# A change to a kernel

A Trainium2 kernel in Tile. Each change is traced through the code before it is run; then its result is given, and at the end why.

## The inputs

From the reference program:

~~~python
D_MODEL = 1024
BATCH = 1
SEQ = 256
DEPTH = 2
HEAD_DIM = 64
HEADS_A = 8
HEADS_B = 8
HEADS_C = 8
WIDTH = HEADS_A * HEAD_DIM
N_BRANCH = 3
ROPE_DIM = HEAD_DIM // 4
ROPE_THETA = 500000.0
MOBA_BLOCK = 256
MOBA_TOPK = 3
MOBA_Q_CHUNK = 32
IDX_HEADS = 8
IDX_DIM = 64
DSA_TOPK_MAX = 256
Q_BLOCK = 128
RMS_EPS = 1e-6
SECTION_SIZES = (
    WIDTH, WIDTH, WIDTH, WIDTH,
    WIDTH, WIDTH, WIDTH, WIDTH,
    WIDTH, WIDTH, WIDTH, WIDTH,
    IDX_HEADS * IDX_DIM, IDX_DIM, IDX_HEADS,
    HEADS_C,
    N_BRANCH * D_MODEL,
)
D_IN = sum(SECTION_SIZES)
SPLIT_POINTS = tuple(int(v) for v in np.cumsum(SECTION_SIZES)[:-1])
kernel_name = "hybrid_moba_dsa_fox_gated_trunk"
_drawn_inputs = setup_inputs
def setup_inputs(seed: int = 0) -> dict:
    key = jax.random.key(seed)
    ks = jax.random.split(key, 8)
    x = jax.random.normal(ks[0], (BATCH, SEQ, D_MODEL), jnp.float32)
    norm_gain = 1.0 + 0.05 * jax.random.normal(ks[1], (DEPTH, D_MODEL), jnp.float32)
    w_in = jax.random.normal(ks[2], (DEPTH, D_MODEL, D_IN), jnp.float32) * D_MODEL ** -0.5
    forget_bias = 3.0 + 0.5 * jax.random.normal(ks[3], (DEPTH, HEADS_C), jnp.float32)
    w_branch = jax.random.normal(ks[4], (DEPTH, N_BRANCH, WIDTH, D_MODEL), jnp.float32) * WIDTH ** -0.5
    w_out = jax.random.normal(ks[5], (DEPTH, D_MODEL, D_MODEL), jnp.float32) * (0.5 * D_MODEL ** -0.5)
    final_gain = 1.0 + 0.05 * jax.random.normal(ks[6], (D_MODEL,), jnp.float32)
    return {"x": x, "norm_gain": norm_gain, "w_in": w_in, "forget_bias": forget_bias,
            "w_branch": w_branch, "w_out": w_out, "final_gain": final_gain}
def setup_inputs(seed=0):
    import zlib
    import numpy as np
    out = dict(_drawn_inputs(seed))
    spreads = {}
    factors = {'norm_gain': 4.025}
    for name, (base, spread) in spreads.items():
        noise = np.random.default_rng([zlib.crc32(name.encode()), seed]).standard_normal(out[name].shape)
        drawn = base * np.exp(spread * noise) if base else spread * noise
        out[name] = __import__('jax').numpy.asarray(drawn.astype(out[name].dtype))
    for name, factor in factors.items():
        out[name] = (out[name] * factor).astype(out[name].dtype)
    return out
~~~

## The kernel

This version passes the check below. Parts that the changes do not touch are left out, as marked.

~~~python
from contextlib import ExitStack
import numpy as np
import concourse.bass as bass
import concourse.tile as tile
from concourse import mybir
from concourse._compat import with_exitstack
F32 = mybir.dt.float32
F32R = mybir.dt.float32r
AF = mybir.ActivationFunctionType
ALU = mybir.AluOpType
L = 2
S = 256
D = 1024
DIN = 9808
W = 512
KC = D // 128
EPS = 1e-6
MASKED = 1e30
FLOOR = -3.0e38
TAKEN = -3.3e38
COL = dict(qa=0, ka=512, va=1024, ga=1536, qb=2048, kb=2560, vb=3072, gb=3584,
           qc=4096, kc=4608, vc=5120, gc=5632, qi=6144, ki=6656, mg=6736)
NR = {"a": 0, "b": 1, "c": 2}
C_ID, C_UT, C_MASK, C_ROPE, C_TOK, C_FB, C_END = 0, 128, 256, 512, 1024, 1088, 1152
ATANH = (2.0, 0.666663146821, 0.400249102795, 0.279606027472, 0.281783350867)
SWAP = list(range(8, 16)) + list(range(0, 8)) + list(range(16, 32))
R_RING = 6
R_RAW = 4
MOVING = {("V", 0): 192, ("V", 1): 256, ("C", 0): 192, ("C", 1): 320, ("O", 0): 192, ("O", 1): 320}
TAIL = {"ACT": 95.0, "DVE": 85.0, "POOL": 0.0, "PE": 0.0, "SP": 0.0}
STEP = 24.0
SPLIT_LEAD = 2.0
MARGIN = 200.0
QK_MARGIN = 1000.0
WARM = 12
MTH = 8
NC1 = 4
LAND = 1200.0
X1_KEY = -94.7
NORM_KEY = (-50, -46)
W_KEY = (-50, 0.5)
PARTS = ((0, 1), (1, 2), (2, 4), (4, 8))
NB1 = 2
UNIT_ORDER = ((6, 1), (3, 1), (3, 2), (2, 1), (1, 2), (1, 1))
EARLY = 1.5
HT_KEY = (-50, 0.5)
BANKS = ("proj", "s", "t", "o")
def constants(forget_bias):
    c = np.zeros((128, C_END), np.float32)
    i = np.arange(128)
    c[:, C_ID:C_ID + 128] = np.eye(128)
    c[:, C_UT:C_UT + 128] = i[:, None] <= i[None, :]
    diag = np.where(i[None, :] <= i[:, None], 0.0, MASKED)
    c[:, C_MASK + 128:C_MASK + 256] = diag
    inv = np.power(np.float32(500000.0), -np.arange(0, 16, 2, dtype=np.float32) / np.float32(16))
    ang = np.arange(S, dtype=np.float32)[None, :] * inv.astype(np.float32)[:, None]
    cos, sin = np.cos(ang).astype(np.float32), np.sin(ang).astype(np.float32)
    ct = np.ones((128, S), np.float32)
    st = np.zeros((128, S), np.float32)
    for b in (0, 64):
        ct[b:b + 8] = cos
        ct[b + 8:b + 16] = cos
        st[b:b + 8] = -sin
        st[b + 8:b + 16] = sin
    c[:, C_ROPE:C_ROPE + 256] = ct
    c[:, C_ROPE + 256:C_ROPE + 512] = st
    for t in range(2):
        cs, sn = cos[:, t * 128:(t + 1) * 128].T, sin[:, t * 128:(t + 1) * 128].T
        c[:, C_TOK + 16 * t:C_TOK + 16 * t + 16] = np.concatenate([cs, cs], 1)
        c[:, C_TOK + 32 + 16 * t:C_TOK + 48 + 16 * t] = np.concatenate([-sn, sn], 1)
    c[:, C_FB:C_FB + 8 * L] = forget_bias.reshape(1, 8 * L)
    return c
SHIFT = {
    22: -4, 23: -6, 25: -1.5, 28: -2, 29: -4, 32: -1, 34: -1, 35: -4.5, 47: -0.5, 71: -4, 72: -4.5, 82: -4, 90: -4,
    91: -4, 100: -8, 224: -4, 226: -6, 231: -6, 274: -2.5, 315: -6, 321: 1, 330: -1, 338: -1, 339: -4, 340: -1,
    341: -3, 342: 0.5, 343: -2.5, 345: -1, 348: -2, 351: 1, 375: -2, 377: -3, 382: -1, 396: 1, 399: -2, 436: 1,
    448: -2, 455: -4, 476: -4, 478: -4, 479: -4, 482: -7.5, 484: -7.5, 487: -4, 490: -1, 492: -2, 499: -3, 520: -1,
    524: -0.5, 525: -1, 528: -6, 533: -3, 536: -2, 541: -4.5, 545: -0.5, 576: -11.5, 578: -1, 581: -0.5, 618: -1,
    632: -2, 641: -1, 652: -2, 653: 2, 654: -4, 661: -2, 681: -0.5, 688: -5, 767: -1, 797: -1, 842: 2, 873: 2,
    883: -1, 885: -1, 887: -1, 888: -1, 898: -2, 961: -1, 964: -1, 967: -2, 974: -2, 1081: -2, 1087: 1, 1142: -2,
    1151: 1, 1175: -1, 1191: -1, 1215: 1, 1224: -2, 1229: -0.5, 1235: -4.5, 1241: -4, 1244: -2, 1290: -5,
    1292: -0.5, 1323: -6, 1327: -6.5, 1342: -2, 1356: 2, 1364: 1, 1368: -2, 1372: -1.5, 1374: -1, 1375: -2,
    1376: -2, 1379: 2, 1380: -2, 1402: -2, 1436: -1, 1451: -0.5, 1466: -1, 1715: 1, 1722: -1, 1726: 2, 1737: -1,
    1738: -7, 1749: 2, 1755: 1, 1763: 1, 1767: -2, 1768: 2, 1781: 2, 1787: -2, 1811: -1, 1816: -2, 1822: 1,
    1830: -1, 1832: 2, 1833: -2, 1835: -1, 1852: -1, 1856: -1, 1881: -0.5, 1953: 1, 1992: -5, 1998: -2, 2000: -2,
    2001: -0.5, 2004: -4, 2006: -4, 2007: -1, 2009: -2, 2013: -1, 2018: -1, 2038: -1, 2039: -8.5, 2040: -6,
    2043: -5, 2044: -8, 2046: -4, 2048: -2, 2049: -0.5, 2050: -1, 2051: -0.5, 2052: 1.5, 2056: -4, 2059: -3.5,
    2082: -4, 2106: -4, 2121: -1.5, 2131: -4, 2140: -2, 2145: -2, 2160: -0.5, 2166: -4, 2210: -2, 2279: 1, 2336: -2,
    2350: 2, 2413: 2, 2475: 2, 2488: -1, 2495: -1, 2594: -2, 2739: -2, 2743: -1, 2744: -2, 2748: 2, 2749: -2,
    2751: -1, 2768: 2, 2789: -2, 2791: 1, 2794: -2.5, 2795: 1, 2804: -5, 2811: 2, 2833: -2, 2837: -1, 2839: -3,
    2842: -2, 2851: -4, 2862: -5, 2876: -4, 2881: -2, 2889: -5, 2890: 2, 2950: -5, 2951: -1, 2954: -3, 2955: -3,
}
CUR = [""]
PLAN_T = [0]
PREV = {}
class Tok:
    def __init__(self):
        self.w, self.r = [], []
class Buf(Tok):
    def __init__(self, tag):
        super().__init__()
        self.tag, self.left, self.slot, self.end = tag, 0, None, 0.0
        self.no, self.last = None, None
# ... lines 104 to 106 left out
class Plan:
    def __init__(self):
        self.ops, self.tags, self.made, self.taken = [], {}, {}, {}
    def tag(self, name, tiles):
        self.tags[name] = [[0.0, t] for t in tiles]
# ... lines 112 to 141 left out
    def seen(d, e):
        if d.eng == e == "PE":
            return d.end
        if d.eng == "SP":
            return d.done + d.lag
        return d.done + (1500.0 if e == "SP" else 200.0 if d.eng == "PE" else 79.0 if e == "POOL" else 33.0)
    def run(self, slack):
        free, last = {"SP": 1700.0}, {}
# ... lines 150 to 225 left out
def t_act(n, ps):
    return (51.0 if ps else 94.0) + n / 1.2
def t_dve(n):
    return 68.0 + n / 0.96
def t_dve2(n):
    return 68.0 + n / 1.92
def t_pool(n):
    return 735.0
def t_mm(n):
    return (0.4414 if n < 512 else 0.4506) * n + 0.35
@with_exitstack
def hybrid_trunk(ctx, tc, x, w_in, w_branch, w_out, final_gain, consts, out):
    nc = tc.nc
    PE, ACT, DVE, POOL = nc.tensor, nc.scalar, nc.vector, nc.gpsimd
    pool = ctx.enter_context(tc.tile_pool(name="sb", bufs=1))
    psum = ctx.enter_context(tc.tile_pool(name="ps", bufs=1, space=bass.MemoryType.PSUM))
    ctx.enter_context(tc.manual_schedule())
    plan = Plan()
    def tag(name, n, shape, dt=F32):
        plan.tag(name, [pool.tile(shape, dt, name=f"{name}{i}") for i in range(n)])
    def ptag(name, n):
        plan.tag(name, [psum.tile([128, 512], F32, name=f"{name}{i}") for i in range(n)])
    def T(b):
        return b.slot[1]
    def pe(fn, cost, reads, writes, key, name="", margin=0.0, touch=()):
        o = plan.op([("PE", cost, fn)], reads, writes, key, 0.0, name, touch)
        o.margin = margin
        return o
    def act(fn, n, ps, reads, writes, key, name="", extra=0.0, touch=(), half=False):
        o = plan.op([("ACT", t_act(n, ps) + extra, fn)], reads, writes, key, 0.0, name, touch)
        o.half = half
    def dve(fn, n, reads, writes, key, name="", cost=None, touch=(), port=False, half=False):
        o = plan.op([("DVE", cost or t_dve(n), fn)], reads, writes, key, 0.0, name, touch)
        o.port, o.half = port, half
    def gps(fn, n, reads, writes, key, name="", cost=None):
        return plan.op([("POOL", cost or t_pool(n), fn)], reads, writes, key, 0.0, name)
    def dma(fn, nbytes, reads, writes, key, name="", lag=1900.0):
        return plan.op([("SP", nbytes / 330.0, fn)], reads, writes, key, lag, name)
    wh = [pool.tile([128, 1152], F32R, name=f"wh{i}") for i in range(R_RING)]
    fz = pool.tile([128, 6, 16], F32, name="fz")
    wl = [pool.tile([128, 1152], F32R, name=f"wl{i}") for i in range(R_RING)]
    ncs = pool.tile([128, 2, 8], F32, name="ncs")
    csum = pool.tile([128, 2, 8], F32, name="csum")
    V = [pool.tile([128, 2, 8, 128], F32R, name=f"v{i}") for i in range(2)]
    qs = [[pool.tile([128, S], F32R, name=f"q{p}{i}") for i in range(3)] for p in "hxy"]
    widx = pool.tile([128, 2, 8], F32, name="widx")
    hTh = pool.tile([128, KC, S], F32R, name="hTh")
    hTl = pool.tile([128, KC, S], F32R, name="hTl")
    og = [[pool.tile([128, 4, S], F32R, name=f"og{i}{p}") for p in "hl"] for i in range(2)]
    NBD = 3
    bd = [[pool.tile([128, 2, S], F32R, name=f"bd{i}{p}") for p in "hl"] for i in range(NBD)]
    pts = [pool.tile([128, 2, 384], F32R, name=f"pt{p}") for p in "hl"]
    cst = pool.tile([128, C_END], F32, name="cst")
    ident = cst[:, C_ID:C_ID + 128]
    ut = cst[:, C_UT:C_UT + 128]
    def causal(n):
        return cst[:, C_ROPE - n:C_ROPE]
    tok_t = [cst[:, C_TOK + 32 * i:C_TOK + 32 * i + 32].rearrange("p (t c) -> p t c", t=2) for i in range(2)]
    rope_t = (cst[:, C_ROPE:C_ROPE + 256], cst[:, C_ROPE + 256:C_ROPE + 512])
    ones = pool.tile([128, 128], F32, name="ones")
    xg = pool.tile([128, D + 128], F32, name="xg")
    gT = xg[:, D:D + L * KC].rearrange("p (l k) -> p l k", l=L)
    xs = [xg, pool.tile([128, D], F32, name="x1")]
    tmp6 = pool.tile([128, 1536], F32, name="tmp6")
    acc = pool.tile([128, KC, S], F32, name="acc")
    isc = pool.tile([128, 384], F32, name="isc")
    selb = pool.tile([128, 384], F32, name="selb")
    wf = pool.tile([128, S], F32, name="wf")
    cT = wf[:, :]
    half = pool.tile([128, 1], F32, name="half")
    small = pool.tile([128, 2, 4], F32, name="small")
    fsum = pool.tile([128, 2, 5], F32, name="fsum")
    kt = pool.tile([128, 2, 80], F32, name="kt")
    k_id, k_rope, k_gT, k_bdz, k_cst, k_wf, k_widx, k_lf, k_cs = (Tok() for _ in range(9))
    k_kt, k_kr = [Tok() for _ in range(2)], Tok()
    k_cT, k_row = Tok(), [Tok() for _ in range(6)]
    k_isc = [Tok() for _ in range(2)]
    k_selb = [Tok() for _ in range(2)]
    k_tmp = [Tok() for _ in range(2)]
    k_sq = [[Tok() for _ in range(5)] for _ in range(2)]
    k_x = [[Tok() for _ in range(2)] for _ in range(2)]
    k_ss = [[Tok() for _ in range(3)] for _ in range(2)]
    k_hT = [[[Tok() for _ in range(KC)] for _ in range(2)] for _ in range(2)]
    k_V = [[[Tok() for _ in range(2)] for _ in range(4)] for _ in range(2)]
    k_og = [[[Tok() for _ in range(4)] for _ in range(2)] for _ in range(2)]
    k_acc = [Tok() for _ in range(KC)]
    tag("raw", R_RAW, [128, 2048])
    plan.tag("wh", wh)
    plan.tag("wl", wl)
    plan.tag("qx", qs[1])
    plan.tag("qy", qs[2])
    plan.tag("qh", qs[0])
    plan.tag("pth", pts[:1])
    plan.tag("ptl", pts[1:])
    plan.tag("bd", bd)
    for nm, n, cols, dt in (("rsh", 2, S, F32), ("rr", 3, S, F32),
                            ("th", 1, S, F32), ("g", 2, S, F32), ("e", 4, 384, F32), ("st", 8, 8, F32),
                            ("fb", 2, 384, F32), ("ot", 2, S, F32), ("t8", 4, 8, F32), ("mth", MTH, S, F32)):
        tag(nm, n, [128, cols], dt)
    kr = pool.tile([128, 2, 2, 16], F32, name="kr")
    ptag("proj", 3)
    ptag("s", 2)
    ptag("t", 2)
    ptag("o", 1)
    chunks, pieces = {}, {}
    def shifted(kind, l):
        at = MOVING[kind, l]
        return [slice((at - base) % 512 // 4, (at - base) % 512 // 4 + 1024) for base in (128, 0)]
    def piece(key, ckey, ap, cshape, sel, shape, k, at=(slice(0, 1024), slice(0, 1024))):
        if key in pieces:
            return pieces[key]
        if ckey not in chunks:
            c = chunks[ckey] = Buf("raw")
            ca, cb = cshape
            def load():
                c.v = T(c)[:, :ca * cb].rearrange("p (a b) -> p a b", a=ca)
                nc.sync.dma_start(c.v, ap)
            dma(load, 512 * ca * cb * (1 if cb >= 128 else 2), [], [c], k - 12, f"dma {ckey}")
        c = chunks[ckey]
        a, b = shape
        p = pieces[key] = (Buf("wh"), Buf("wl"))
        def hi():
            p[0].v = T(p[0])[:, at[0]][:, :a * b].rearrange("p (a b) -> p a b", a=a)
            ACT.activation(p[0].v, sel(c.v), AF.Copy)
        def lo():
            p[1].v = T(p[1])[:, at[1]][:, :a * b].rearrange("p (a b) -> p a b", a=a)
            DVE.tensor_tensor(p[1].v, sel(c.v), p[0].v.bitcast(F32), op=ALU.subtract)
        act(hi, a * b, False, [c], [p[0]], k - SPLIT_LEAD, f"hi {key}")
        dve(lo, a * b, [c, p[0]], [p[1]], k - SPLIT_LEAD, f"lo {key}", port=True)
        return p
    def win_b(l, c0, i, k):
        src = w_in[l][:, c0:c0 + 256].rearrange("(k p) c -> p k c", p=128)
        return piece(("B", l, c0, i), ("B", l, c0), src, [8, 256],
                     lambda r: r[:, :, i * 128:(i + 1) * 128], [8, 128], k)
    def rows_a(kind, w, l, c0, i, k):
        src = w[l][(i // 2) * 512:(i // 2 + 1) * 512, c0:c0 + 512].rearrange("(k p) c -> p k c", p=128)
        a = (i % 2) * 2
        return piece((kind, l, c0, i), (kind, l, c0, i // 2), src, [4, 512], lambda r: r[:, a:a + 2, :], [2, 512], k,
                     shifted("O" if kind == "O" else "V", l))
    def wbr(l, n, j, k):
        src = w_branch[l][n][:, (j // 2) * 256:(j // 2 + 1) * 256].rearrange("(k p) c -> p k c", p=128)
        return piece(("Y", l, n, j // 2), ("Y", l, n, j // 2), src, [4, 256], lambda r: r, [4, 256], k)
    def split_to(hi, lo, src, n, ps, reads, wh, wl, key, scale=None, name=""):
        if scale is None:
            act(lambda: ACT.activation(hi(), src(), AF.Copy), n, ps, reads, [wh], key, name)
            dve(lambda: DVE.tensor_tensor(lo(), src(), hi().bitcast(F32), op=ALU.subtract), n,
                reads + [wh], [wl], key, name, port=not ps)
        else:
            act(lambda: ACT.activation(hi(), src(), AF.Copy, scale=scale), n, ps, reads, [wh], key, name)
            dve(lambda: DVE.scalar_tensor_tensor(lo(), src(), scale, hi().bitcast(F32), op0=ALU.mult,
                                                 op1=ALU.subtract), n, reads + [wh], [wl], key, name, port=not ps)
    def mm_ops(o, terms, cost, writes, key, name, first, last):
        n = len(terms)
        def emit():
            for i, (a, b, _) in enumerate(terms):
                PE.matmul(o(), a(), b(), start=first and i == 0, stop=last and i == n - 1)
        reads = list({id(r): r for t in terms for r in t[2]}.values())
        pe(emit, cost * n, reads, writes, key, name)
    units = [0]
    def unit(name):
        units[0] += 1
        return units[0] - 1
    hT_all = [[t for tl in k_hT[p] for t in tl] for p in range(2)]
    def unit_b(name, get, npart=128):
        u = unit(name)
        p = get(u)
        ps = Buf("proj")
        o = lambda: T(ps)[:npart, :S]
        his = [(lambda k=k: p[0].v[:, k], lambda k=k, h=h: h[:, k], [p[0]] + hT_all[i])
               for k in range(KC) for i, h in enumerate((hTh, hTl))]
        los = [(lambda k=k: p[1].v[:, k], lambda k=k: hTh[:, k], [p[1]] + hT_all[0]) for k in range(KC)]
        g, i, j = [], 0, 0
        for nh, nl in UNIT_ORDER:
            g += his[i:i + nh] + los[j:j + nl]
            i, j = i + nh, j + nl
        n = UNIT_ORDER[0][0]
        for a, b in ((0, n), (n, 12), (12, 18), (18, 24)):
            mm_ops(o, g[a:b], t_mm(256), [ps], u, name, a == 0, b == 24)
        return u, ps
    def unit_a(name, gets, t, ah, al, ra, c=0, n=512):
        u = unit(name)
        ps = Buf("proj")
        o = lambda: T(ps)[:, :n]
        for i in range(4):
            p = gets[i](u)
            g = []
            for k in (2 * i, 2 * i + 1):
                wh = lambda p=p, k=k: p[0].v[:, k % 2, c:c + n]
                g += [(lambda k=k: ah(k, t), wh, [p[0]] + ra[0](k)), (lambda k=k: al(k, t), wh, [p[0]] + ra[1](k))]
            for k in (2 * i, 2 * i + 1):
                wl = lambda p=p, k=k: p[1].v[:, k % 2, c:c + n]
                g += [(lambda k=k: ah(k, t), wl, [p[1]] + ra[0](k))]
            mm_ops(o, g, t_mm(n), [ps], u, name, i == 0, i == 3)
        return u, ps
    def rope(ps, key, np_=128):
        c, s = rope_t
        sh, r = Buf("rsh"), Buf("rr")
        a = lambda: T(ps)[:np_, :S]
        dve(lambda: DVE.stream_shuffle(T(sh)[:np_], a(), SWAP), S, [ps], [sh], key, "rope")
        gps(lambda: POOL.tensor_tensor(T(sh)[:np_], T(sh)[:np_], s[:np_], op=ALU.mult), S, [k_rope], [sh], key, "rope")
        dve(lambda: DVE.tensor_tensor(T(r)[:np_], a(), c[:np_], op=ALU.mult), S, [ps, k_rope], [r], key, "rope")
        gps(lambda: POOL.tensor_tensor(T(r)[:np_], T(r)[:np_], T(sh)[:np_], op=ALU.add), S, [sh], [r], key, "rope")
        return r
    def new_bd():
        b = Buf("bd")
        return b, [[Tok(), Tok(), Tok()] for _ in range(2)]
    HD = D // 2
# ... lines 433 to 447 left out
    def rstd(t, key, early):
        if not early:
            dve(lambda: DVE.scalar_tensor_tensor(small[:, t, 2:3], small[:, t, 0:1], EPS, small[:, t, 1:2], op0=ALU.add,
                                                 op1=ALU.add), 1, [k_ss[t][0], k_ss[t][1]], [k_ss[t][2]], key, "mean", 90.0)
        gps(lambda: POOL.tensor_tensor(small[:, t, 3:4], small[:, t, 2:3], half, op=ALU.pow), 0, [], [k_ss[t][2]],
            key, "rstd", 560.0)
    def scaled(i, src, t, reads, key):
        r = small[:, t, 3:4]
        o = tmp6[:, i * HD:(i + 1) * HD]
        if i == 0:
            act(lambda: ACT.activation(o, src, AF.Copy, scale=r), HD, False, reads + [k_ss[t][2]], [k_tmp[i]], key,
                "norm", 93.0)
        else:
            dve(lambda: DVE.tensor_scalar(o, src, r, None, op0=ALU.mult), HD, reads + [k_ss[t][2]], [k_tmp[i]], key,
                "norm", t_dve2(HD) + 61.0)
        return o
    def norm_to_hT(l, t, key, keys=None):
# ... lines 465 to 481 left out
        for b in range(KC // step):
# ... lines 483 to 485 left out
            def tr(b=b, ps=ps):
                for k in range(step):
                    c = b * step + k
                    PE.transpose(T(ps)[:, k * 128:(k + 1) * 128], tmp6[:, c * 128:(c + 1) * 128], ident)
            pe(tr, 110.0 * step, [k_tmp[b * step // 4], k_id] + parts[b:b + 1], [ps], key, "hT")
            for k in range(step):
                c = b * step + k
                sl = (slice(None), c, slice(t * 128, (t + 1) * 128))
                src = lambda ps=ps, k=k: T(ps)[:, k * 128:(k + 1) * 128]
                g = gT[:, l, c:c + 1]
                act(lambda sl=sl, src=src, g=g: ACT.activation(hTh[sl], src(), AF.Copy, scale=g), 128, True,
                    [ps, k_gT], [k_hT[0][t][c]], key, "hT", 93.0)
            for k in range(step):
                c = b * step + k
                sl = (slice(None), c, slice(t * 128, (t + 1) * 128))
                src = lambda ps=ps, k=k: T(ps)[:, k * 128:(k + 1) * 128]
                g = gT[:, l, c:c + 1]
# ... lines 503 to 519 left out
    def final_mean(t, key):
        s = lambda i: fsum[:, t, i:i + 1]
        dve(lambda: DVE.scalar_tensor_tensor(s(3), s(0), EPS, s(1), op0=ALU.add, op1=ALU.add), 1, k_sq[t][:2], [k_sq[t][3]],
            key, "mean", 90.0)
        return s(3)
    def final_norm(t, out_rows, key, parts):
# ... lines 526 to 534 left out
        A, B, C = slice(0, c), slice(c, e), slice(e, D)
# ... lines 536 to 548 left out
    def gate_rows(heads, writes, key):
        def load():
            for hd in heads:
                j = hd % 6
                nc.sync.dma_start(tmp6[:, j * S:(j + 1) * S], cT[hd::8, :].unsqueeze(1).to_broadcast([16, 8, S]))
        dma(load, 512 * S * len(heads), [k_cT], writes, key, "rows")
    def write_q(src, n_ps, key, scale=None, name="q"):
        q = Buf("qh"), Buf("qx"), Buf("qy")
        up, dn = slice(0, 64), slice(64, 128)
        split_to(lambda: T(q[0]), lambda: T(q[2]), src[0], S, n_ps, [src[1]], q[0], q[2], key, scale, name)
        kx = [Tok(), Tok()]
# ... lines 560 to 567 left out
    def scores(q, k, ktoks, key, margin=MARGIN, shared=False):
# ... lines 569 to 571 left out
        def go():
            qh, x = T(q[0]), [T(q[1]), T(q[2])]
            kh, kl = T(k)
            for o, sl, n in ((T(s0)[:, :256], slice(0, 128), 128), (T(s1), slice(128, 256), 256)):
                PE.matmul(o.rearrange("p (h c) -> p h c", h=2), qh[:, sl], kl[:, :, :n], start=True, stop=False)
                for h in range(2):
                    PE.matmul(o[:, h * n:(h + 1) * n], x[h][:, sl], kh[:, 0 if shared else h, :n], start=False, stop=h == 1)
        pe(go, 811.0, [q[0], q[1], q[2], k] + kx + kt, [s0, s1], key, "qk", margin)
        return s0, s1
    class Pair:
        def __init__(self, mixer, p, vi, oi):
            self.mixer, self.p, self.vi, self.oi = mixer, p, vi, oi
        def ev_q(self, ps, key):
            key -= EARLY
            if self.mixer == "c":
                self.q = write_q((lambda: T(ps)[:, :S], ps), True, key, -0.125)
            else:
                r = rope(ps, key)
                self.q = write_q((lambda: T(r), r), False, key, -0.125)
        def ev_k(self, ps, key):
            self.k, self.kt = new_bd()
            src = ps if self.mixer == "c" else rope(ps, key - EARLY)
            write_bd(src, self.k, self.kt, key - EARLY, self.mixer == "c")
            self.attend(key + 1)
        def ev_g(self, ps, key):
            th = Buf("th")
            g = self.g = Buf("g")
            key -= EARLY
            act(lambda: ACT.activation(T(th), T(ps)[:, :S], AF.Tanh, scale=0.5), S, True, [ps], [th], key, "g")
            dve(lambda: DVE.scalar_tensor_tensor(T(g), T(th), 1.0, T(ps)[:, :S], op0=ALU.add, op1=ALU.mult), S,
                [th, ps], [g], key, "g")
            if hasattr(self, "o"):
                self.gated()
# ... lines 605 to 620 left out
        def attend(self, key):
# ... lines 622 to 640 left out
                    def on_act(t=t, a=a, n=n, e=e, st=st):
                        ACT.activation(T(e)[:, a:a + n], T(e)[:, a:a + n], AF.Copy, scale=T(st)[:, 4 + t:5 + t])
                    def on_dve(t=t, a=a, n=n, e=e, st=st):
                        DVE.tensor_scalar(T(e)[:, a:a + n], T(e)[:, a:a + n], T(st)[:, 4 + t:5 + t], None, op0=ALU.mult)
# ... lines 645 to 650 left out
            for h in range(2):
                ps = Buf("t")
                def tr(h=h, ps=ps):
                    for i in range(3):
                        PE.transpose(T(ps)[:, i * 128:(i + 1) * 128], T(es[h])[:, i * 128:(i + 1) * 128], ident)
                pe(tr, 334.0, ke[h] + [k_id], [ps], key, "pT", MARGIN, touch=[es[h]])
                src = lambda ps=ps: T(ps)[:, :384]
# ... lines 658 to 663 left out
            def av():
                a, b = slice(0, 256), slice(256, 384)
                for h in range(2):
                    hd = 2 * self.p + h
                    ov = T(o)[:, h * S:(h + 1) * S]
                    PE.matmul(ov, v[:, 0, hd], T(ph)[:, h, a], start=h == 0, stop=False)
                    PE.matmul(ov[:, 128:], v[:, 1, hd], T(ph)[:, h, b], start=False, stop=h == 1)
                    PE.matmul(ov[:64, 128:], v[:, 1, hd, :64], T(pl)[:, h, b], start=False, stop=False, skip_group_check=h == 1)
                    PE.matmul(ov[:64], v[:, 0, hd, :64], T(pl)[:, h, a], start=False, stop=h == 1, skip_group_check=h == 1)
            kv = [t for p in k_V[self.vi] for t in p]
            pe(av, 700.0, kv + [ph, pl] + [t for h in kp for t in h], [o], key, "av", MARGIN)
# ... lines 675 to 677 left out
        def gated(self):
# ... lines 679 to 681 left out
            for h in range(2):
                r = slice(64 * h, 64 * h + 64)
                act(lambda r=r, h=h: ACT.activation(T(t)[r], T(o)[64:, h * S:(h + 1) * S], AF.Copy), S, True,
                    [o], [kt[h]], key, "og", touch=[t], half=True)
# ... lines 686 to 693 left out
    def write_bd(src, b, toks, key, ps, shared=False):
        up, dn = slice(0, 64), slice(64, 128)
        if not shared:
            act(lambda: ACT.activation(T(b)[0], T(src)[:, :S].unsqueeze(1).to_broadcast([128, 2, S]), AF.Copy), 2 * S, ps, [src],
# ... lines 698 to 701 left out
        for h, o in enumerate((up, dn)):
            g, x = (0, up) if shared else (h, o)
            s = lambda x=x: T(src)[x, :S]
            hi = lambda x=x, g=g: T(b)[0][x, g]
            lo = lambda o=o, h=h: T(b)[1][o, h]
            if not (shared and h):
                y = dn if x is up else up
                act(lambda hi=hi, y=y, g=g: ACT.activation(T(b)[0][y, g], hi().bitcast(F32), AF.Copy), S, False, [toks[g][0]],
                    [toks[g][1]], key, "bd", touch=[b], half=True)
            dve(lambda hi=hi, lo=lo, s=s: DVE.tensor_tensor(lo(), s(), hi().bitcast(F32), op=ALU.subtract), S,
                [src, k_bdz, toks[g][0]], [toks[h][2]], key, "bd", touch=[b], port=not ps, half=True)
    def index_keys(key):
# ... lines 714 to 719 left out
        ps = Buf("t")
        def tr():
            for t in range(2):
                PE.transpose(T(ps)[:64, t * 128:(t + 1) * 128], kt[:, t, :64], ident)
        pe(tr, 130.0, k_kt + [k_id], [ps], key, "kT", MARGIN)
        b, toks = new_bd()
        write_bd(ps, b, toks, key, True, shared=True)
        return b, toks
    def forget(l, key):
# ... lines 729 to 732 left out
        def pre():
            DVE.tensor_tensor(z, kt[:, :, 72:80], fb, op=ALU.add)
            DVE.scalar_tensor_tensor(na, z, -1.0, z, op0=ALU.mult, op1=ALU.min)
# ... lines 736 to 750 left out
        def cum():
            PE.matmul(T(cs)[:, :16], ut, lf.rearrange("p t c -> p (t c)"), start=True, stop=False)
            PE.matmul(T(cs)[:, 8:16], ones, lf[:, 0], start=False, stop=True)
        pe(cum, 400.0, [k_lf, k_cst], [cs], key + 10, "csum", MARGIN)
        w = lambda: T(cs)[:, :16].rearrange("p (t c) -> p t c", t=2)
# ... lines 756 to 760 left out
        def tr2():
            for t in range(2):
                PE.transpose(T(pt)[:, t * 128:(t + 1) * 128], wf[:, t * 128:(t + 1) * 128], ident)
        pe(tr2, 225.0, [k_rep, k_id], [pt], key + 10, "cT", MARGIN)
        act(lambda: ACT.activation(cT, T(pt)[:, :S], AF.Copy), S, True, [pt], [k_rep, k_cT], key + 10, "cT")
    def index_scores(p, ps, kb, ktoks, key):
        r = rope(ps, key)
        q = write_q((lambda: T(r), r), False, key, name="qi")
        s0, s1 = scores(q, kb, ktoks, key + 1, QK_MARGIN, True)
        base = (p % 2) * 768
        rel = [tmp6[:, base:base + 256], tmp6[:, base + 256:base + 768]]
        act(lambda: ACT.activation(rel[0], T(s0)[:, :256], AF.Relu), 256, True, [s0], [k_tmp[p % 2]], key + 1, "relu")
        act(lambda: ACT.activation(rel[1], T(s1), AF.Relu), 512, True, [s1], [k_tmp[p % 2]], key + 1, "relu")
# ... lines 774 to 809 left out
    def unit_m(l, n, j, gates):
        c0 = COL["mg"] + n * D + (j // 2) * 256
        u, ps = unit_b(f"m{n}{j}", lambda k: win_b(l, c0, j % 2, k))
        if n == 0:
            act(lambda: ACT.activation(acc[:, j], T(ps)[:, :S], AF.Tanh, scale=0.5), S, True, [ps], [k_acc[j]], u - EARLY, "mth")
            return
        th = gates[n, j] = Buf("mth")
        act(lambda: ACT.activation(T(th), T(ps)[:, :S], AF.Tanh, scale=0.5), S, True, [ps], [th], u - EARLY, "mth")
    def merged(j):
        v = V[j // 4].rearrange("p t h c -> p (t h c)")
        i = j % 4
        return [v[:, (2 * i + p) * S:(2 * i + p + 1) * S] for p in range(2)]
    k_mg = [k_V[j // 4][j % 4] for j in range(KC)]
    def unit_y(l, n, j, oi, gates, rank):
        u = unit(f"y{n}{j}")
        p = wbr(l, n, j, u)
        ps = Buf("proj")
        gh, gl = og[oi]
        cs = slice((j % 2) * 128, (j % 2) * 128 + 128)
        o = lambda: T(ps)[:, :S]
        g = []
# ... lines 831 to 835 left out
        for a in (0, 6):
            mm_ops(o, g[a:a + 6], t_mm(256), [ps], u, f"y{n}{j}", a == 0, a == 6)
        ac = acc[:, j]
        if rank == 0:
            dve(lambda: DVE.scalar_tensor_tensor(ac, ac, 1.0, T(ps)[:, :S], op0=ALU.add, op1=ALU.mult), S,
                [ps], [k_acc[j]], u - EARLY, "y")
            return
        th = gates[n, j]
        t = th
        dve(lambda: DVE.scalar_tensor_tensor(T(t), T(t), 1.0, T(ps)[:, :S], op0=ALU.add, op1=ALU.mult), S,
            [ps], [t], u - EARLY, "y")
        plan.op([("DVE", t_dve(S), lambda: DVE.tensor_tensor(ac, ac, T(t), op=ALU.add)),
                 ("POOL", t_pool(S), lambda: POOL.tensor_tensor(ac, ac, T(t), op=ALU.add))], [t], [k_acc[j]], u, 0.0, "y").port = True
        if rank == 2:
            h, lo = merged(j)
            kh, kl = k_mg[j]
            split_to(lambda: h, lambda: lo, lambda: ac, S, False, [k_acc[j]], kh, kl, u, 0.5, "mg")
    DVE.memset(ones, 1.0)
    DVE.memset(half, -0.5)
    ACT.activation(fsum[:, 0, 0:1], ones[:, 0:1], AF.Copy)
    warm = plan.tags["t"][0][1]
    for _ in range(WARM):
        PE.matmul(warm[:, :128], ones, ones, start=True, stop=True)
    xr = (x[:, :D + L * KC], x[:, D + L * KC:])
    orr = out.rearrange("b (t p) d -> (b t) p d", p=128)
    def load(dst, src, n, writes, key, name, lag=1900.0):
        dma(lambda: nc.sync.dma_start(dst, src), n, [], writes, key, name, lag)
    for a, b, w in ((0, HD, [k_x[0][0]]), (HD, D + L * KC, [k_x[0][1], k_gT])):
        load(xs[0][:, a:b], xr[0][:, a:b], 512 * (b - a), w, -102 + a / HD, "x0", LAND)
    def identity():
        POOL.memset(ident, 0.0)
        POOL.affine_select(out=ident, in_=ident, compare_op=ALU.not_equal, fill=1.0, base=0, pattern=[[-1, 128]],
                           channel_multiplier=1)
    gps(identity, 0, [], [k_id], -98, "ident", 900.0)
    def late_loads():
        for i in range(2):
            load(xs[1][:, i * HD:(i + 1) * HD], xr[1][:, i * HD:(i + 1) * HD], 512 * HD, [k_x[1][i]], X1_KEY + 0.01 * i, "x1", LAND)
        load(cst[:, C_ROPE:], consts[:, C_ROPE:], 512 * 640, [k_rope], -12 + 1.5, "rope")
        load(cst[:, C_UT:C_ROPE], consts[:, C_UT:C_ROPE], 512 * 384, [k_cst], -12 + 2.5, "cst")
    late_loads()
    dve(lambda: DVE.memset(isc, 0.0), 384, [], [k_isc[0], k_isc[1]], 0.5, "zero")
    for b in bd:
        for t in b[1:]:
            z = t.rearrange("p h c -> p (h c)")
            plan.op([(e, c, lambda z=z, f=f, a=a: f(z[:, a:a + 256], isc[:, :256]))
                     for e, c, f in (("DVE", t_dve2(256), DVE.tensor_copy),) for a in (0,)],
                    [k_isc[0], k_isc[1]], [k_bdz], 1.0, 0.0, "zero")
            dve(lambda z=z: DVE.tensor_copy(z[:, 256:], isc[:, :256]), 256, [k_isc[0], k_isc[1]], [k_bdz], 1.0, "zero",
                t_dve2(256))
    hA = (lambda k, t: hTh[:, k, t * 128:(t + 1) * 128], lambda k, t: hTl[:, k, t * 128:(t + 1) * 128])
    mA = (lambda k, t: merged(k)[0][:, t * 128:(t + 1) * 128], lambda k, t: merged(k)[1][:, t * 128:(t + 1) * 128])
    def v_units(l, m, vi):
        gets = [lambda k, i=i: rows_a("A", w_in, l, COL["v" + m], i, k) for i in range(4)]
        for t in range(2):
            ra = [lambda k, p=p, t=t: [k_hT[p][t][k]] for p in range(2)]
            u, ps = unit_a(f"v{m}{t}", gets, t, hA[0], hA[1], ra)
            v_out(ps, t, vi, [ps], u)
    def v_out(ps, t, vi, deps, key, h0=0, nh=8):
        hi, lo = V[vi][:, t, h0:h0 + nh, :64], V[vi][:, t, h0:h0 + nh, 64:]
        n = nh * 64
        src = lambda: T(ps)[:, :n].rearrange("p (h c) -> p h c", h=nh)
        kv = [k for i in (2 * t, 2 * t + 1) for k in k_V[vi][i]]
        act(lambda: ACT.activation(hi, src(), AF.Copy), n, True, deps, kv, key, "v", touch=[ps])
        dve(lambda: DVE.tensor_tensor(lo, src(), hi.bitcast(F32), op=ALU.subtract), n, deps, kv, key, "v", touch=[ps])
    def first_v():
        us, at = [unit("va0"), unit("va1")], shifted("V", 0)
        ps = [Buf("proj"), Buf("proj")]
        left, done = [24, 24], [[], []]
        raws = [Buf("raw"), Buf("raw")]
        for i in range(KC):
            c = raws[i // 4]
            if i % 2 == 0:
                ph, pl = Buf("wh"), Buf("wl")
            v = lambda b, w, i=i: T(b)[:, at[w]][:, (i % 2) * 512:(i % 2 + 1) * 512]
            rv = lambda c=c, i=i: T(c)[:, (i % 4) * 512:(i % 4 + 1) * 512]
            src = w_in[0][i * 128:(i + 1) * 128, COL["va"]:COL["va"] + 512]
            kr, kh, kl = Tok(), Tok(), Tok()
            plan.op([("SP", 512 * 512 / 330.0, lambda rv=rv, src=src: nc.sync.dma_start(rv(), src))], [], [kr], -95 + 0.2 * i, LAND,
                    f"dma va{i}", touch=[c])
            key = W_KEY[0] + W_KEY[1] * i
            if i:
                key = max(key, HT_KEY[0] + HT_KEY[1] * (i - 0.5))
            plan.op([("ACT", t_act(512, False), lambda v=v, rv=rv, ph=ph: ACT.activation(v(ph, 0), rv(), AF.Copy)),
                     ("DVE", t_dve2(512), lambda v=v, rv=rv, ph=ph: DVE.tensor_copy(v(ph, 0), rv()))],
                    [kr], [kh], key, 0.0, f"hi va{i}", touch=[c, ph])
            dve(lambda v=v, rv=rv, ph=ph, pl=pl: DVE.tensor_tensor(v(pl, 1), rv(), v(ph, 0).bitcast(F32), op=ALU.subtract),
                512, [kr, kh], [kl], key + 0.05, f"lo va{i}", touch=[c, ph, pl], port=True)
            for t in range(2):
                for w, h, kw, kx, n in ((ph, hA[0], kh, 0, 0), (ph, hA[1], kh, 1, 0), (pl, hA[0], kl, 0, 1)):
                    def emit(t=t, w=w, h=h, i=i, v=v, n=n):
                        left[t] -= 1
                        PE.matmul(T(ps[t]), h(i, t), v(w, n), start=left[t] == 23, stop=left[t] == 0)
                    k = Tok()
                    done[t].append(k)
                    pe(emit, t_mm(512), [kw, k_hT[kx][t][i]], [k], us[t] - 10, f"va{t}", touch=[ps[t], w])
        for t in range(2):
            v_out(ps[t], t, 0, done[t], us[t])
    def va_units(l, vi):
        fine = False
        us, at = [unit(f"vc{h}{t}") for h in "lr" for t in range(2)], shifted("C", l)
        def rows(raw, c, n, k0, k1, key):
            tok = Tok()
            src = w_in[l][k0 * 128:k1 * 128, c:c + n].rearrange("(k p) c -> p k c", p=128)
            dst = lambda: T(raw)[:, :8 * n].rearrange("p (k c) -> p k c", k=8)[:, k0:k1]
            plan.op([("SP", 512 * n * (k1 - k0) * (1 if n >= 128 else 2) / 330.0, lambda: nc.sync.dma_start(dst(), src))], [],
                    [tok], key, 1900.0, f"dma va{c}", touch=[raw])
            return tok
        def split(p, n, w, c, x0, x1, raw, cols, k0, reads, toks, key):
            dst = lambda i: T(p[i])[:, at[i]][:, :n * w].rearrange("p (k c) -> p k c", k=n)[:, x0:x1, c:c + cols]
            src = lambda: T(raw)[:, :8 * cols].rearrange("p (k c) -> p k c", k=8)[:, k0 + x0:k0 + x1]
            m = (x1 - x0) * cols
            ways = [("ACT", t_act(m, False), lambda: ACT.activation(dst(0), src(), AF.Copy))]
            if fine:
                ways.append(("DVE", t_dve2(m), lambda: DVE.tensor_copy(dst(0), src())))
            plan.op(ways, reads + [k_hT[1][0][KC - 1]], toks[0], key, 0.0, "hi va", touch=[raw, p[0]])
            dve(lambda: DVE.tensor_tensor(dst(1), src(), dst(0).bitcast(F32), op=ALU.subtract), m, reads + toks[0], toks[1],
                key + 0.5, "lo va", touch=[raw, *p], port=True)
        for side, (w, slots) in enumerate(((256, ((0, 4), (4, 8))), (336, ((0, 3), (3, 6), (6, 8))))):
            u = us[2 * side:2 * side + 2]
            ps = [Buf("proj"), Buf("proj")]
            left, done = [24, 24], [[], []]
            raw = Buf("raw")
            parts = (((0, 2), (2, 4), (4, 8)), slots)[side] if fine else ((0, 8),)
            kr = {}
            for i, (a, b) in enumerate(parts):
                tok = rows(raw, COL["vc"] + 256 * side, 256, a, b, VA_DMA[side][i] if fine else u[0] - 12)
                kr.update({x: tok for x in range(a, b)})
            if side:
                rk = Buf("raw")
                kk = rows(rk, COL["ki"], 80, 0, 8, VA_DMA[2] if fine else u[0] - 12)
            for i, (a, b) in enumerate(slots):
                p, n = [Buf("wh"), Buf("wl")], b - a
                tk = [[Tok() for _ in range(n)] for _ in range(2)]
                hk = VA_HI[2 * side + i] if fine else u[0] - SPLIT_LEAD
                for x0, x1 in ((0, 2), (2, 4)) if fine and not side and not i else ((0, n),):
                    split(p, n, w, 0, x0, x1, raw, 256, a, list({id(kr[a + x]): kr[a + x] for x in range(x0, x1)}.values()),
                          [tk[0][x0:x1], tk[1][x0:x1]], hk)
                kt2 = [[Tok()], [Tok()]]
                if side:
                    split(p, n, w, 256, 0, n, rk, 80, a, [kk], kt2, hk)
                for t in range(2):
                    for wi, hi in ((0, 0), (0, 1), (1, 0)):
                        for js in [(x,) for x in range(n)] if fine and not side and not i else (range(n),):
                            def emit(t=t, wi=wi, hi=hi, js=js, p=p, n=n, a=a, w=w, ps=ps, left=left):
                                for x in js:
                                    left[t] -= 1
                                    PE.matmul(T(ps[t])[:, :w], hA[hi](a + x, t), T(p[wi])[:, at[wi]][:, :n * w].rearrange(
                                        "p (k c) -> p k c", k=n)[:, x], start=left[t] == 23, stop=left[t] == 0)
                            k = Tok()
                            done[t].append(k)
                            pe(emit, len(js) * (t_mm(w) + 4.6), [tk[wi][x] for x in js] + (kt2[wi] if side else []) +
                               [k_hT[hi][t][a + x] for x in js], [k], u[t] - (10 if fine else 0), f"v{side}{t}", touch=[ps[t], p[wi]])
            for t in range(2):
                v_out(ps[t], t, vi, done[t], u[t], 4 * side, 4)
                if side:
                    act(lambda t=t, ps=ps: ACT.activation(kt[:, t], T(ps[t])[:, 256:336], AF.Copy), 80, True, done[t], [k_kt[t]],
                        u[t], "kt", touch=[ps[t]])
        return us[3]
    def pair_unit(l, m, pr, kind, p):
        c0 = COL[kind + m] + (p // 2) * 256
        u, ps = unit_b(f"{kind}{m}{p}", lambda k: win_b(l, c0, p % 2, k))
        getattr(pr, "ev_" + kind)(ps, u)
    def mixer(l, m, vi, oi):
        prs = [Pair(m, p, vi, oi) for p in range(4)]
        return [lambda kind=kind, p=p: pair_unit(l, m, prs[p], kind, p)
                for hf in range(2) for kind in ("qkg" if hf else "qgk") for p in (2 * hf, 2 * hf + 1)]
    def m_of(l, n, gates, js):
        return [lambda j=j: unit_m(l, n, j, gates) for j in js]
    def y_of(l, n, oi, rank, gates, js):
        return [lambda j=j: unit_y(l, n, j, oi, gates, rank) for j in js]
    def between(main, fill, first=0):
        main = [main[i:i + 2] for i in range(0, len(main), 2)]
        fill = [fill[i:i + 2] for i in range(0, len(fill), 2)]
        r, n = [], len(main) - first
        for i, f in enumerate(main):
            r += f
            if i >= first:
                for g in fill[(i - first) * len(fill) // n:(i - first + 1) * len(fill) // n]:
                    r += g
        return r
    def alternate(a, b):
        r = []
        for i in range(0, max(len(a), len(b)), 2):
            r += a[i:i + 2] + b[i:i + 2]
        return r
    k_fg = Tok()
    for t in range(2):
        norm_to_hT(0, t, NORM_KEY[t], HT_KEY if t == 0 else None)
    for l in range(L):
        gates = {}
        if l == 0:
            first_v()
        else:
            v_units(l, "a", 0)
        u = va_units(l, 1)
        kb, ktoks = index_keys(u)
        forget(l, u + 1)
        def index_unit(p):
            u, ps = unit_b(f"qi{p}", lambda k: win_b(l, COL["qi"] + (p // 2) * 256, p % 2, k))
            index_scores(p, ps, kb, ktoks, u)
            if p == 3:
                select(u + 3, 2.0)
        first = [lambda p=p: index_unit(p) for p in range(4)] + mixer(l, "a", 0, 0)
        for f in between(first, m_of(l, 0, gates, range(8)) + m_of(l, 2, gates, range(NC1))):
            f()
        gate_rows(range(2), k_row + k_tmp, units[0] - 12)
        for f in between(m_of(l, 2, gates, range(NC1, NC1 + 2)) + mixer(l, "c", 1, 1),
                         alternate(y_of(l, 0, 0, 0, gates, range(8)), m_of(l, 2, gates, range(NC1 + 2, 8))), 1):
            f()
        v_units(l, "b", 0)
        for f in between(mixer(l, "b", 0, 0), alternate(y_of(l, 2, 1, 1, gates, range(8)), m_of(l, 1, gates, range(NB1)))):
            f()
# ... lines 1048 to 1054 left out
        for hh in range(2):
            gets = [lambda k, i=i: rows_a("O", w_out, l, hh * 512, i, k) for i in range(4)]
            for t in range(2):
                ra = [lambda k, p=p: [k_mg[k][p]] for p in range(2)]
                cols = [(0, 256), (256, 256)] if last and hh + t == 2 else [(0, 512)]
                for i, (c, n) in enumerate(cols):
                    u, ps = unit_a(f"o{hh}{t}", gets, t, mA[0], mA[1], ra, c, n)
                    c += hh * 512
# ... lines 1063 to 1067 left out
                if last and hh == 1:
                    final_norm(t, orr[t], u - 4, 1 + len(cols))
                elif hh == 1:
                    norm_to_hT(l + 1, t, u - 2)
    PLAN_T.append(plan)
    PLAN_T[0] = plan.run({"PE": 0.0, "ACT": 0.0, "DVE": 0.0})
_INS = ['x', 'norm_gain', 'w_in', 'forget_bias', 'w_branch', 'w_out', 'final_gain']
_OUTS = [((1, 256, 1024), 'float32')]
def kernel(**inputs):
# ... lines 1077 to 1084 left out
    for name, a in feed.items():
        arrays[f"in_{name}_dram"] = a
        args.append(nc.dram_tensor(f"in_{name}_dram", a.shape, mybir.dt.from_np(a.dtype), kind="ExternalInput").ap())
    for i, (shape, dtype) in enumerate(_OUTS):
        dt = mybir.dt.from_np(np.dtype(dtype))
        args.append(nc.dram_tensor(f"out_{i}_dram", shape, dt, kind="ExternalOutput").ap())
# ... lines 1091 to 1095 left out
~~~

## The check

Each version is built for the chip and then run in the instruction-level simulator with its race detector on. The run must end, and the outputs must be finite and agree with the reference within bounds. A version can fail by a data race, a semaphore race, a deadlock, NaN or inf, wrong values, a read of memory that it has not written, or a refusal by the build. The simulator fills memory that was never written with NaN and refuses most reads of bytes that still belong to an earlier tile. Tile gives a tile its slot at its first write; tiles of one tag take their slots in the order in which the code first writes them, while other ready work may be reordered; a deadlock over slots is found when the kernel is built.

## Change 1, to the kernel above

~~~diff
--- before.py
+++ after.py
@@ -26,7 +26,7 @@
 SWAP = list(range(8, 16)) + list(range(0, 8)) + list(range(16, 32))
 R_RING = 6
 R_RAW = 4
-MOVING = {("V", 0): 192, ("V", 1): 256, ("C", 0): 192, ("C", 1): 320, ("O", 0): 192, ("O", 1): 320}
+MOVING = {"V": (192, 192), "C": (128, 0), "CK": (384, 384), "O": (128, 128)}
 TAIL = {"ACT": 95.0, "DVE": 85.0, "POOL": 0.0, "PE": 0.0, "SP": 0.0}
 STEP = 24.0
 SPLIT_LEAD = 2.0
@@ -328,9 +328,9 @@
     ptag("t", 2)
     ptag("o", 1)
     chunks, pieces = {}, {}
-    def shifted(kind, l):
-        at = MOVING[kind, l]
-        return [slice((at - base) % 512 // 4, (at - base) % 512 // 4 + 1024) for base in (128, 0)]
+    def shifted(kind):
+        at = MOVING[kind]
+        return [slice((a - base) % 512 // 4, (a - base) % 512 // 4 + 1024) for a, base in zip(at, (128, 0))]
     def piece(key, ckey, ap, cshape, sel, shape, k, at=(slice(0, 1024), slice(0, 1024))):
         if key in pieces:
             return pieces[key]
@@ -361,7 +361,7 @@
         src = w[l][(i // 2) * 512:(i // 2 + 1) * 512, c0:c0 + 512].rearrange("(k p) c -> p k c", p=128)
         a = (i % 2) * 2
         return piece((kind, l, c0, i), (kind, l, c0, i // 2), src, [4, 512], lambda r: r[:, a:a + 2, :], [2, 512], k,
-                     shifted("O" if kind == "O" else "V", l))
+                     shifted("O" if kind == "O" else "V"))
     def wbr(l, n, j, k):
         src = w_branch[l][n][:, (j // 2) * 256:(j // 2 + 1) * 256].rearrange("(k p) c -> p k c", p=128)
         return piece(("Y", l, n, j // 2), ("Y", l, n, j // 2), src, [4, 256], lambda r: r, [4, 256], k)
@@ -898,7 +898,7 @@
         act(lambda: ACT.activation(hi, src(), AF.Copy), n, True, deps, kv, key, "v", touch=[ps])
         dve(lambda: DVE.tensor_tensor(lo, src(), hi.bitcast(F32), op=ALU.subtract), n, deps, kv, key, "v", touch=[ps])
     def first_v():
-        us, at = [unit("va0"), unit("va1")], shifted("V", 0)
+        us, at = [unit("va0"), unit("va1")], shifted("V")
         ps = [Buf("proj"), Buf("proj")]
         left, done = [24, 24], [[], []]
         raws = [Buf("raw"), Buf("raw")]
@@ -932,7 +932,7 @@
             v_out(ps[t], t, 0, done[t], us[t])
     def va_units(l, vi):
         fine = False
-        us, at = [unit(f"vc{h}{t}") for h in "lr" for t in range(2)], shifted("C", l)
+        us, ats = [unit(f"vc{h}{t}") for h in "lr" for t in range(2)], [shifted("C"), shifted("CK")]
         def rows(raw, c, n, k0, k1, key):
             tok = Tok()
             src = w_in[l][k0 * 128:k1 * 128, c:c + n].rearrange("(k p) c -> p k c", p=128)
@@ -941,7 +941,7 @@
                     [tok], key, 1900.0, f"dma va{c}", touch=[raw])
             return tok
         def split(p, n, w, c, x0, x1, raw, cols, k0, reads, toks, key):
-            dst = lambda i: T(p[i])[:, at[i]][:, :n * w].rearrange("p (k c) -> p k c", k=n)[:, x0:x1, c:c + cols]
+            dst = lambda i: T(p[i])[:, ats[w > 256][i]][:, :n * w].rearrange("p (k c) -> p k c", k=n)[:, x0:x1, c:c + cols]
             src = lambda: T(raw)[:, :8 * cols].rearrange("p (k c) -> p k c", k=8)[:, k0 + x0:k0 + x1]
             m = (x1 - x0) * cols
             ways = [("ACT", t_act(m, False), lambda: ACT.activation(dst(0), src(), AF.Copy))]
@@ -979,7 +979,7 @@
                             def emit(t=t, wi=wi, hi=hi, js=js, p=p, n=n, a=a, w=w, ps=ps, left=left):
                                 for x in js:
                                     left[t] -= 1
-                                    PE.matmul(T(ps[t])[:, :w], hA[hi](a + x, t), T(p[wi])[:, at[wi]][:, :n * w].rearrange(
+                                    PE.matmul(T(ps[t])[:, :w], hA[hi](a + x, t), T(p[wi])[:, ats[w > 256][wi]][:, :n * w].rearrange(
                                         "p (k c) -> p k c", k=n)[:, x], start=left[t] == 23, stop=left[t] == 0)
                             k = Tok()
                             done[t].append(k)
~~~

### Trace

1. The diff, in order.
- `MOVING` becomes a dict keyed by kind alone, each value a pair (hi address, lo address): V, C, CK, O.
- `shifted(kind, l)` becomes `shifted(kind)`. It zips the pair with bases (128, 0) and returns two column slices, index 0 for `wh` tiles and index 1 for `wl` tiles.
- `rows_a` drops `l` from its `shifted` call. This touches the weight pieces of `v_units` and of the `w_out` units.
- `first_v` calls `shifted("V")`.
- `va_units` replaces `at` by `ats`, a list of two slice pairs (C and CK).
- `split` takes its destination from `ats[w > 256][i]`.
- `emit` takes the moving operand from `ats[w > 256][wi]`.
No pool tag, PSUM bank, token, tile shape, key or cost changes.

2. The slices by hand. Old: 192 gives hi (192-128)/4 = 16 and lo 48; 256 gives 32 and 64; 320 gives 48 and 80. New:
- V (192, 192): hi 64/4 = 16, lo 192/4 = 48, the same as the old layer 0.
- C (128, 0): hi 0, lo 0.
- CK (384, 384): hi 256/4 = 64, lo 384/4 = 96.
- O (128, 128): hi 0, lo 128/4 = 32.
`//` and `%` bind equally and go left to right, so the expression is ((a-base) % 512) // 4, never above 127. The zip order is hi with base 128 and lo with base 0, matching the order of the old comprehension.

3. Does any slice leave its tile? `wh` and `wl` are `[128, 1152]`. The furthest new slice is 96:1120, below 1152. The used part is at most 1024 columns. `p[1].v = T(p[1])[:, at[1]][:, :a * b]` with [2, 512] takes all 1024: for V lo 48:1072, for O lo 32:1056. No operand goes out of bounds.

4. Do writer and reader in `rows_a` pieces agree? `piece` sets `p[0].v` inside `hi()` and `p[1].v` inside `lo()`, and `unit_a` reads `p[0].v[:, k % 2, c:c + n]` and `p[1].v[...]`. The reader uses the stored view, so any offset is carried along. The split `ACT.activation(p[0].v, ...)` and the subtraction `p[0].v.bitcast(F32)` use the same view. For `kind == "A"` the key is "V", for "O" it is "O"; both exist in the dict. Values therefore do not depend on the offset.

5. `first_v`. `v = lambda b, w, i=i: T(b)[:, at[w]][:, (i % 2) * 512:(i % 2 + 1) * 512]`. For i = 0, hi is columns 16:528 and lo 48:560. For i = 1, hi is 528:1040 and lo 560:1072. i = 7 is the odd half again. The matmul reads `v(w, n)` with n = 0 for `ph` and 1 for `pl`, the index used by the writes `v(ph, 0)` and `v(pl, 1)`. These numbers equal the old ones for layer 0, so nothing moves here.

6. `va_units`, side 0. `w` is 256, so `w > 256` is False, index 0, pair C. The slots are (0, 4) and (4, 8), n = 4, so n*w = 1024 and the slice 0:1024 holds it. `split(p, n, w, 0, 0, 4, raw, 256, a, ...)` writes `[:, 0:4, 0:256]`, all 1024 columns. `emit` with w=256 bound as a default reads x = 0..3 of the same view. Writer and reader both index False.

7. `va_units`, side 1. `w` is 336, `w > 256` is True, index 1, pair CK. The slots have n = 3, 3, 2; n*w is 1008, 1008, 672. The hi view is 64:1072 for n = 3, the lo view 96:1104. The first `split` writes columns 0:256 of each x, the second, with `c` = 256 and `cols` = 80, columns 256:336. `emit` reads all 336 per x, and lists `tk[wi][x]` for every x plus `kt2[wi]`. Could the second `split` choose the other pair? It is passed the same `w` (336), not `cols`, so no. In the last slot, n = 2, both use 2*336. Every byte read was written under the same offset.

8. Late binding: is `ats` or `w` seen wrongly when the lambdas run later in `plan.run`? `ats` is assigned once per `va_units` call and never rebound. Inside `split`, `w`, `p`, `n` are parameters, fixed per call. In `emit`, `w=w`, `wi=wi`, `p=p`, `n=n` are defaults. The outer loop rebinding `w` from 256 to 336 therefore cannot move a side 0 access into CK. Had `w` been free in `emit`, this would break; the default closes it.

9. Leftover uses of the old names. In the printed body of `va_units` the only uses of `at` were in `split` and `emit`, both changed. The printed callers of `shifted` are `rows_a`, `first_v`, `va_units`, all with one argument. The left-out lines are unchanged by the diff; none can be checked for another caller.

10. Slot reuse. The six `wh` slots are shared among pieces with offset 0 (`win_b`, `wbr`) and shifted ones. A later piece at 96 overlaps an earlier one at 0 only partly. Is the write after the old matmul reads still ordered? Each user is a `Buf` or lists it in `touch=[raw, p[0]]`, `touch=[ps[t], p[wi]]`, so the slot's lifetime is per buffer, not per column. Overlapping accesses to one tile are also tracked by the framework, which generates the semaphores. Mixed offsets (0 beside 16, 48, 80) were in use before; the new ones add no new relation. Stale columns below 64 or 96 are not read by the new owner. The allocator in `run` is left out, but its inputs (tags, tokens, keys, costs) are unchanged.

11. Operand legality. The Trainium skill's SBUF page asks that an operand start at a multiple of its element size; all offsets are whole fp32 elements, multiples of 16 of them. Partition starts are unchanged, so is the dtype F32R on the written tile and the matmul operand. The moving sizes 256, 336 and 512 fit one bank as before. PSUM start and stop flags follow `left[t]`, counted 23 down to 0: side 0 runs 2 slots * 3 * 4 = 24, side 1 (3+3+2)*3 = 24, untouched.

12. Weighing. The change only shifts where split weights sit inside tiles already large enough, evidently for the moving operand's address. The riskiest access is the lo side 1 view at 96:1104 of `wl`, closed by the width 1152 and by `ats[w > 256]` being the same in `split` and `emit`. No fault was found, and the forecast is that the version passes.

Verdict before the run: it passes the check (chance of passing: 96 in 100).

### Result

The version passed the check. It also gave the right result on a Trainium2 chip.

## Why change 1 passed

A near version read memory that it had not written, or went out of bounds:

~~~text
RuntimeError: Attempt to read data for sbuf tensor wh4_67 (id: 10) accessed memory that's partially uninitialized
~~~

From that version to this one:

~~~diff
--- before.py
+++ after.py
@@ -980,5 +980,5 @@
                                 for x in js:
                                     left[t] -= 1
-                                    PE.matmul(T(ps[t])[:, :w], hA[hi](a + x, t), T(p[wi])[:, ats[side][wi]][:, :n * w].rearrange(
+                                    PE.matmul(T(ps[t])[:, :w], hA[hi](a + x, t), T(p[wi])[:, ats[w > 256][wi]][:, :n * w].rearrange(
                                         "p (k c) -> p k c", k=n)[:, x], start=left[t] == 23, stop=left[t] == 0)
                             k = Tok()
~~~

The views are built when the schedule runs, not when the loop is traced: `emit` is handed to `pe(...)`, and `plan.run` at the end of `hybrid_trunk` issues the work. Any name that `emit` leaves free then has the value the loop left behind. This version picks the pair by `ats[w > 256][wi]`, and `w=w` is a default of `emit`, so side 0 keeps 256 and pair C, side 1 keeps 336 and pair CK. `split` takes `w` as a parameter, so writer and reader agree.

The near version read `ats[side][wi]`. `side` is not among the defaults of `emit`; after the loop it is 1. Side 0 matmuls then took the CK slices, hi 64:1088 and lo 96:1120, while `split` had written 0:1024 of both tiles. For x = 3 the hi operand is columns 832:1088, of which 1024:1088 lie past the written part. That fits the message, "partially uninitialized" on a `wh` tile; which matmul met it is likely such a side 0 one, since the message does not name it. For x = 0 the operand would be 64:320, written but displaced by 64 columns.

The deciding rule is Python's late binding of closure names, and it comes from the code.

The trace in hindsight. The forecast was right. Step 8 decided it: it asked whether `ats` or `w` is seen wrongly when the lambdas run later, and closed it with the default `w=w`; the near version shows the same hazard through `side`. Steps 6 and 7 supplied the matching slices. Step 10 rested partly on the left-out slot allocator in `run` and on a general statement about the framework's tracking; the pass settles that doubt for this schedule in the simulator, and the separate chip run gave the right result.

To carry over. When an index into a table of offsets is added inside a function that runs after its loop has ended, check that every name in the index is bound per iteration (default or parameter), and that writer and reader choose the same entry.
